# A change to a kernel

A Trainium2 kernel in raw Bass. Each change is traced through the code before it is run; then its result is given, and at the end why.

## The inputs

From the reference program:

~~~python
D_MODEL = 1024
BATCH = 1
SEQ = 1024
DEPTH = 2
GRID_W = 64
Q_BLOCK = 128
HEAD_DIM = 64
EPS = 1e-6
ROPE_THETA = 10000.0
A_HEADS = 8
A_KV_HEADS = 2
A_GROUPS = A_HEADS // A_KV_HEADS
A_Q = A_HEADS * HEAD_DIM
A_KV = A_KV_HEADS * HEAD_DIM
A_OUT = A_Q
B_HEADS = 8
B_NOPE = 64
B_ROPE = 32
B_V = 64
B_Q_LORA = 256
B_KV_LORA = 128
B_OUT = B_HEADS * B_V
C_HEADS = 16
C_KV_HEADS = 4
C_GROUPS = C_HEADS // C_KV_HEADS
C_Q = C_HEADS * HEAD_DIM
C_KV = C_KV_HEADS * HEAD_DIM
WINDOW = 128
EVEN_IN = A_Q + 2 * A_KV + A_OUT + B_Q_LORA + B_KV_LORA + B_ROPE + B_OUT
EVEN_MIX = A_OUT + B_OUT
ODD_IN = C_Q + 2 * C_KV + C_Q
ODD_MIX = C_Q
N_EVEN = (DEPTH + 1) // 2
N_ODD = DEPTH // 2
DEPTH_2 = 1
CHUNK = 64
D_MIX = D_MODEL
D_LRU = D_MIX // 2
LRU_BLOCKS = 8
LRU_BLOCK = D_LRU // LRU_BLOCKS
CONV_WIDTH = 4
LRU_C = 8.0
GLA_HEADS = 4
GLA_DV = (D_MIX - D_LRU) // GLA_HEADS
GLA_DK = GLA_DV // 2
GLA_K = GLA_HEADS * GLA_DK
GLA_V = GLA_HEADS * GLA_DV
GATE_RANK = 16
GATE_TAU = 16.0
def setup_inputs(seed=0):
    out = dict(first_inputs(seed))
    for name, value in second_inputs(seed + 1).items():
        if name != "x":
            out[name + "_2"] = value
    return out
def setup_inputs(seed=0):
    import zlib
    import numpy as np
    out = dict(_drawn_inputs(seed))
    spreads = {}
    factors = {'norm_w': 8.0,
     'a_q_norm': 8.0,
     'a_k_norm': 8.0,
     'b_q_lora_norm': 8.0,
     'b_kv_lora_norm': 8.0,
     'c_sink': 8.0,
     'norm1_2': 2.899,
     'lru_ba_2': 36.326,
     'lru_bi_2': 32.542,
     'gla_b_alpha_2': 8.0,
     'gla_norm_2': 6.818,
     'norm2_2': 4.29,
     'final_norm_2': 7.767,
     'conv_b_2': 3.217}
    for name, (base, spread) in spreads.items():
        noise = np.random.default_rng([zlib.crc32(name.encode()), seed]).standard_normal(out[name].shape)
        drawn = base * np.exp(spread * noise) if base else spread * noise
        out[name] = __import__('jax').numpy.asarray(drawn.astype(out[name].dtype))
    for name, factor in factors.items():
        out[name] = (out[name] * factor).astype(out[name].dtype)
    return out
~~~

## The kernel

This version passes the check below. Parts that the changes do not touch are left out, as marked.

~~~python
from contextlib import ExitStack
import numpy as np
import concourse.bass as bass
from concourse import mybir
F32 = mybir.dt.float32
F32R = mybir.dt.float32r
ALU = mybir.AluOpType
ACT = mybir.ActivationFunctionType
AX_X = mybir.AxisListType.X
P = 128
SEQ = 1024
DM = 1024
TT = SEQ // P
DT = DM // P
HALF = 512
HD = 64
EPS = 1e-6
GRID_W = 64
# ... lines 19 to 33 left out
def shape_constants():
# ... lines 35 to 43 left out
    row, col = tok // GRID_W, tok % GRID_W
# ... lines 45 to 47 left out
    at = angles(tok, B_ROPE)
# ... lines 49 to 56 left out
    at, where = 0, {}
# ... lines 58 to 64 left out
    def up(self, *key, by=1):
        self.n += by
        self.values[key] = self.n
        return self.sem, by
    def landed(self, *key):
        return self.up(*key, by=16)
    def at(self, *key):
        return self.sem, (1 if self.known is None else self.known[key])
# ... lines 73 to 79 left out
    def up(self, *key):
        return self.chain.up(self.name, *key)
    def at(self, *key):
        return self.chain.at(self.name, *key)
def rows(i, n=P):
    return slice(i * n, (i + 1) * n)
def halves(h):
    return slice(h * HALF, (h + 1) * HALF)
def build(nc, d, where, known):
    pe, act, dve, pool, sp = nc.tensor, nc.scalar, nc.vector, nc.gpsimd, nc.sync
# ... lines 90 to 100 left out
    ps = ctx.enter_context(nc.psum_tensor("ps", [P, 8, HALF], F32))
    def pair(b, r=slice(0, P)):
        return ps[r, b:b + 2, :].rearrange("p b n -> p (b n)")
# ... lines 104 to 106 left out
    GS = place("GS", 1.0, [P, 2, DT])
    ONEC = place("ONEC", 1.0625, [P, 1])
    CS = place("CS", 1.09375, [P, DT])
    MS, SR, RC, RC2 = (place(n, 1.125 + 0.03125 * i, [P, TT]) for i, n in enumerate(("MS", "SR", "RC", "RC2")))
# ... lines 111 to 118 left out
    IDENT = place("IDENT", 2.0625, [P, P])
# ... lines 120 to 124 left out
    SQX = place("SQX", 35, [P, 3, SEQ])
# ... lines 126 to 135 left out
    FIRST = Stage(X, SQX, HH, HL)
    LAST = Stage(place("XF", 143.5, [P, DT, SEQ]), place("SQF", 67.25, [P, 3, SEQ]), None, None)
# ... lines 138 to 186 left out
        both = WH[:, s, 0:w.kt, 0:w.out]
# ... lines 188 to 216 left out
    def act_evict(t, dst, func=ACT.Copy, scale=1.0):
        act.wait_ge(*w_used.at(t))
        act.activation(dst, pair(2 * (t % 2), slice(0, tiles[t].out)), func, scale=scale).then_inc(*ev_act.up(t))
# ... lines 220 to 257 left out
    sq_made, sq_summed = signal("sq_made"), signal("sq_summed")
    tok_summed, ms_made, sr_made, rc_made = signal("tok_summed"), signal("ms_made"), signal("sr_made"), signal("rc_made")
    spread_made, spread_turned = signal("spread_made"), signal("spread_turned")
    def act_square(n, f, buffer=None, gain=1.0, made=sq_made, summed=sq_summed, at=FIRST):
        buffer = buffer or at.sq
        if f >= 2:
            act.wait_ge(*summed.at(n, f - 2))
        act.activation(buffer[:, f % 2, :], at.x[:, f, :], ACT.Square, scale=gain).then_inc(*made.up(n, f))
    def act_last_square(n, h, buffer=None, gain=1.0, made=sq_made, summed=sq_summed, at=FIRST):
        buffer, f = buffer or at.sq, DT - 1
        act.wait_ge(*summed.at(n, f - 2))
        act.activation(buffer[:, f % 2, halves(h)], at.x[:, f, halves(h)], ACT.Square, scale=gain).then_inc(*made.up(n, f, h))
    def dve_add_last_square(n, h, buffer=SQX, made=sq_made, summed=sq_summed):
# ... lines 271 to 273 left out
        dve.tensor_tensor(buffer[:, 2, halves(h)], buffer[:, 2, halves(h)], buffer[:, f % 2, halves(h)], ALU.add).then_inc(
            *summed.up(n, f, h))
    def dve_no_squares(n, buffer=SQX, summed=sq_summed):
        dve.memset(buffer[:, 2, :], 0.0).then_inc(*summed.up(n, -1))
    def dve_add_square(n, f, buffer=SQX, made=sq_made, summed=sq_summed):
        dve.wait_ge(*made.at(n, f))
        dve.wait_ge(*summed.at(n, f - 1))
        dve.tensor_tensor(buffer[:, 2, :], buffer[:, 2, :], buffer[:, f % 2, :], ALU.add).then_inc(*summed.up(n, f))
    def pe_stay_awake(n, bank):
        for _ in range(n):
            pe.matmul(ps[:, bank, 0:P], IDENT[:, :], IDENT[:, :], start=True, stop=True)
    def pe_token_sums(n, bank, buffer=SQX, summed=sq_summed, by_halves=True):
        if not by_halves:
            pe.wait_ge(*summed.at(n, DT - 1))
        for t in range(TT):
            if by_halves and t % 4 == 0:
                pe.wait_ge(*summed.at(n, DT - 1, t // 4))
            last = pe.matmul(ps[:, bank, t:t + 1], buffer[:, 2, rows(t)], ONEC[:, 0:1], start=True, stop=True)
        last.then_inc(*tok_summed.up(n))
    def act_root(n):
        act.wait_ge(*ms_made.at(n))
        act.activation(SR[:, :], MS[:, :], ACT.Sqrt).then_inc(*sr_made.up(n))
    def dve_inverse_root(n, sums, out):
        dve.tensor_scalar(MS[:, :], sums, 1.0 / DM, EPS, ALU.mult, ALU.add).then_inc(*ms_made.up(n))
        dve.wait_ge(*sr_made.at(n))
        dve.reciprocal(out[:, :], SR[:, :]).then_inc(*rc_made.up(n))
    def dve_spread(n, rc, at=FIRST, spot=None):
        spot = at.sq[:, 0, :] if spot is None else spot
        dve.wait_ge(*rc_made.at(n))
# ... lines 303 to 305 left out
    def pe_spread(n, at=FIRST, spot=None, bank=6):
# ... lines 307 to 345 left out
    def dve_last_residual(t, gate=None, at=FIRST):
        f = DT - 1
        dve.wait_ge(*w_used.at(t))
        for h in range(2):
            dve.scalar_tensor_tensor(at.x[:, f, halves(h)], ps[:, 2 * (t % 2) + h, :], gate[:, f:f + 1] if gate is not None else 1.0,
                                     at.x[:, f, halves(h)], ALU.mult, ALU.add).then_inc(*(ev_dve.up(t) if h else ev_dve.up(t, 0)))
# ... lines 352 to 382 left out
    col, packs = {}, []
# ... lines 384 to 393 left out
        col[name] = COLB[:, r0 + j:r0 + j + 1]
# ... lines 395 to 405 left out
    def sp_mod_rows(n):
# ... lines 407 to 409 left out
        sp.dma_start(MKW[:, n % 2, :], d["ada_w"][layer, rows(k), part * DM:(part + 1) * DM]).then_inc(*mk_loaded[n % 2].landed(n))
# ... lines 411 to 428 left out
    def dve_mod_part(m):
# ... lines 430 to 432 left out
        dve.tensor_tensor(MOD[:, c], ps[:, 6, 0:DT], col["ada_b"][:, c], ALU.add).then_inc(*mod_made.up("part", m))
# ... lines 434 to 436 left out
    def dve_mod_gain(layer):
        dve.scalar_tensor_tensor(GS[:, layer, :], MOD[:, 24 * layer + 8:24 * layer + 16], 1.0,
                                 col["norm_w"][:, 8 * layer:8 * layer + 8], ALU.add, ALU.mult).then_inc(
            *mod_made.up(layer, "gain"))
        dve.wait_ge(*mod_made.at(layer, "gain"))
    def sp_start():
        sp.dma_start(IDENT[:, :], const("ident")).then_inc(*ident_in.landed())
# ... lines 444 to 449 left out
        for k in range(DT):
            if k >= 4:
                sp.wait_ge(*awk_used.at(k - 4))
            sp.dma_start(AWK[:, k % 4, :], d["ada_w"][0, rows(k), 0:2 * DM]).then_inc(*awk_loaded[k % 4].landed(k))
    def pe_start():
# ... lines 455 to 457 left out
        pe.transpose(ps[:, 4, P:2 * P], PACKB[:, :], IDENT[:, :]).then_inc(*packs_turned.up())
# ... lines 459 to 477 left out
    def act_start():
        for t in range(TT):
# ... lines 480 to 482 left out
            act.activation(SQX[:, t % 2, :], XIN[:, t, :], ACT.Square, accum_out=S1[:, t:t + 1]).then_inc(*sums_made.up(t))
            if t == 2:
                act.wait_ge(*cols_copied.at())
                act.activation(CS[:, :], col["c"], ACT.Silu).then_inc(*cs_made.up())
# ... lines 487 to 506 left out
    def dve_start():
# ... lines 508 to 517 left out
        dve.tensor_scalar(MS[:, :], S1[:, :], 1.0 / DM, EPS, ALU.mult, ALU.add).then_inc(*ms_made.up(0))
        dve_row_block(2)
        dve.wait_ge(*sr_made.at(0))
        dve.reciprocal(RC[:, :], SR[:, :]).then_inc(*rc_made.up(0))
# ... lines 522 to 531 left out
        dve.tensor_tensor(MOD[:, 0:16], ps[:, 4, 0:16], col["ada_b"][:, 0:16], ALU.add).then_inc(*mod_made.up(0, "sum", "first"))
        dve.wait_ge(*mod_made.at(0, "sum", "first"))
# ... lines 534 to 549 left out
    def act_modulate():
        act.wait_ge(*mod_made.at(0, "gain"))
        for f in range(DT):
            if f % 2 == 0:
# ... lines 554 to 556 left out
                act.activation(T1[:, 0, :], XN[:, f, :], ACT.Identity, bias=MOD[:, f:f + 1],
                               scale=GS[:, 0, f:f + 1]).then_inc(*act_scaled.up(f))
# ... lines 559 to 624 left out
    def act_rope_copy(t, r, gain, rows_=slice(0, P), square=True, G=None):
        g = (G if G is not None else RG0)[rows_, (r + 1) % 2, :]
        act.wait_ge(*w_used.at(t))
        if not square:
            act.activation(g, pair(2 * (t % 2), rows_), ACT.Copy, scale=gain).then_inc(*ev_act.up(t))
            return
        act.activation(g, pair(2 * (t % 2), rows_), ACT.Copy, scale=gain).then_inc(*rope_copied.up(r))
        act.activation(RSQ[rows_, r % 2, :], pair(2 * (t % 2), rows_), ACT.Square).then_inc(*ev_act.up(t))
# ... lines 633 to 641 left out
    def dve_rope_norm(r):
        ms, sr, rc = (SMR[:, j, :] for j in range(3))
        dve.tensor_scalar(ms, ps[:, 4, 0:2 * TT], 1.0 / HD, EPS, ALU.mult, ALU.add).then_inc(*rope_ms.up(r))
        dve.wait_ge(*rope_sr.at(r))
        dve.reciprocal(rc, sr).then_inc(*rope_rc.up(r))
# ... lines 647 to 649 left out
    def act_rope_root(r):
        act.wait_ge(*rope_ms.at(r))
        act.activation(SMR[:, 1, :], SMR[:, 0, :], ACT.Sqrt).then_inc(*rope_sr.up(r))
# ... lines 653 to 713 left out
    def act_latent(c):
# ... lines 715 to 717 left out
        act.activation(SQ2[:, c, :], pair(2 * (t % 2)), ACT.Square).then_inc(*ev_act.up(t))
    def act_latent_roots():
        for n in range(2):
            act.wait_ge(*lat_ms.at(n))
            act.activation(SML[:, n, 1, :], SML[:, n, 0, :], ACT.Sqrt).then_inc(*lat_sr.up(n))
# ... lines 723 to 726 left out
    def act_even_proj():
# ... lines 728 to 730 left out
        for j, t in enumerate(EVEN_PROJ):
# ... lines 732 to 762 left out
            elif j == 4:
                act.wait_ge(*w_used.at(t))
                act.activation(RWD[0:B_ROPE, :], pair(2 * (t % 2), slice(B_ROPE, 2 * B_ROPE)), ACT.Copy).then_inc(
# ... lines 766 to 785 left out
    def dve_latent_sums():
# ... lines 787 to 789 left out
        dve.tensor_tensor(S1[:, :], ps[:, 4, 0:TT], S1[:, :], ALU.add).then_inc(*lat_ms.up("both"))
        dve.wait_ge(*lat_ms.at("both"))
        dve.tensor_scalar(SML[:, 0, 0, :], S1[:, :], 1.0 / B_QL, EPS, ALU.mult, ALU.add).then_inc(*lat_ms.up(0))
        dve.wait_ge(*lat_summed.at(2))
        dve.tensor_scalar(SML[:, 1, 0, :], ps[:, 6, 0:TT], 1.0 / B_KVL, EPS, ALU.mult, ALU.add).then_inc(*lat_ms.up(1))
        for n in range(2):
            dve.wait_ge(*lat_sr.at(n))
            dve.reciprocal(SML[:, n, 2, :], SML[:, n, 1, :]).then_inc(*lat_rc.up(n))
# ... lines 798 to 811 left out
    def dve_even_proj():
        dve_modulate()
        dve.tensor_scalar(QKG[:, 0:4], col["a_q_norm"].to_broadcast([P, 4]), HD ** -0.5, None, ALU.mult)
        dve.tensor_copy(QKG[:, 4:5], col["a_k_norm"]).then_inc(*qk_gains.up())
# ... lines 816 to 1006 left out
    def dve_dense(D):
        g = D.tag
        for s in range(N + 6):
# ... lines 1010 to 1022 left out
            if 3 <= s < N + 2 and s % 2 == 1:
# ... lines 1024 to 1028 left out
                dve.reciprocal(RI[:, c], RS[:, c]).then_inc(*ri_done.up(g, pg))
# ... lines 1030 to 1245 left out
    def dve_t_inverse(D, u):
        g = D.tag
        dve.wait_ge(*t_sums.at(g, u))
        dve.reciprocal(D.INV[:, :], ps[:, t_sums_bank(u), :]).then_inc(*t_inverse.up(g, u))
    def add_t_part(eng, D, u, k):
        g = D.tag
        eng.wait_ge(*t_exp.at(g, u, k, 1))
        if k == 1:
# ... lines 1254 to 1257 left out
            first = D.PT[:, 0, :, :]
        else:
# ... lines 1260 to 1262 left out
            first = D.SUM[u % 2][:, :, :]
        eng.tensor_tensor(D.SUM[u % 2][:, :, :], first, D.PT[:, k, :, :], ALU.add).then_inc(
# ... lines 1265 to 1535 left out
    def dve_even_out():
# ... lines 1537 to 1546 left out
        dve.wait_ge(*tok_summed.at(1))
# ... lines 1548 to 1649 left out
        bank = q % 8
# ... lines 1651 to 1665 left out
    def pe_odd_proj():
# ... lines 1667 to 1669 left out
        for q in range(len(O_STEPS)):
            pe_odd_product(q)
            if q < 2:
                pe.wait_ge(*ev_act.at(ODD_KV[2 + q]))
                for t in range(TT):
                    last = pe.transpose(pair(4 + 2 * q)[:, rows(t)], VFC[:, q, rows(t)], IDENT[:, :])
                last.then_inc(*vc_turned.up(q))
    def act_odd_high(o):
        for i in range(2):
# ... lines 1679 to 1685 left out
            c = slice(2 * i, 2 * i + 2)
# ... lines 1687 to 1701 left out
    def act_odd_copies(q):
        j, o = O_STEPS[q]
        act.wait_ge(*od_used.at(q))
        for g, n, sign in O_SHARES[o]:
            if od_sharers(j, g, n)[0] == o:
# ... lines 1707 to 1712 left out
                act.activation(od_out(j, g, n), ps[:, q % 8, :], ACT.Copy, scale=float(sign)).then_inc(*od_copied.up(j, o, g, n))
# ... lines 1714 to 1718 left out
    def act_odd_proj():
# ... lines 1720 to 1724 left out
        act.activation(SP8[:, 0, :], col["lambda"], ACT.Abs).then_inc(*soft.up("abs"))
        act.wait_ge(*soft.at("abs"))
        act.activation(SP8[:, 1, :], SP8[:, 0, :], ACT.Exp, scale=-1.0).then_inc(*soft.up("exp"))
        for i in range(2):
            act_evict(ODD_KV[i], KC[:, i, :], scale=HD ** -0.5)
# ... lines 1730 to 1783 left out
    def dve_odd_sum(o):
        for i in range(2):
            c, e = slice(2 * i, 2 * i + 2), slice(DT // 2 + 2 * i, DT // 2 + 2 * i + 2)
# ... lines 1787 to 1804 left out
    def dve_odd_low(o):
        for i in range(2):
            c = slice(2 * i, 2 * i + 2)
# ... lines 1808 to 1810 left out
    def dve_odd_adds(q):
        j, o = O_STEPS[q]
        for g, n, sign in O_SHARES[o]:
            sharers = od_sharers(j, g, n)
            i = sharers.index(o)
# ... lines 1816 to 1823 left out
    def dve_softplus():
        lam, terms = col["lambda"], 9
# ... lines 1826 to 1828 left out
        dve.reciprocal(SP8[:, 3, :], SP8[:, 2, :]).then_inc(*soft.up("over"))
# ... lines 1830 to 1877 left out
    C_RS, C_RI, C_NM = (place(n, 117.5 + 0.03125 * i, [P, 2, 4]) for i, n in enumerate(("C_RS", "C_RI", "C_NM")))
# ... lines 1879 to 1899 left out
    def pe_c_scores(g):
        i, n = g // TT, g % TT
        lo, hi, _ = window(n)
        w, keys = (hi - lo) * P, slice(lo * P, hi * P)
# ... lines 1904 to 1917 left out
    def pe_c_turn(g):
# ... lines 1919 to 1921 left out
        for k in range(nk):
# ... lines 1923 to 1926 left out
            for e in range(2):
                for p in range(2):
                    last = pe.transpose(ps[:, 4 + k, rows(2 * e + p)], C_PR[g % 2][:, 2 * p + e, rows(3 - nk + k)], IDENT[:, :])
            last.then_inc(*c_turned.up(g, k))
    def pe_c_spread(g):
# ... lines 1932 to 1934 left out
        for p in range(2):
            last = pe.transpose(ps[:, 7, rows(2 + p)], C_RID[g % 2][:, rows(p)], IDENT[:, :])
# ... lines 1937 to 1947 left out
        last = len(O_STEPS)
# ... lines 1949 to 1981 left out
    def dve_c_inverse(g):
# ... lines 1983 to 1985 left out
        dve.reciprocal(C_RI[:, g % 2, :], C_RS[:, g % 2, :]).then_inc(*c_inverse.up(g))
# ... lines 1987 to 2020 left out
    def act_c_raise(g, p, e):
# ... lines 2022 to 2027 left out
        act.activation(C_PR[g % 2][:, hd, c0:WIN + 1], C_SB[:, hd, c0:WIN + 1], ACT.Exp, bias=C_NM[:, g % 2, hd:hd + 1],
                       scale=-1.0, accum_out=C_RS[:, g % 2, hd:hd + 1]).then_inc(*c_raised.up(g, p, e))
# ... lines 2030 to 2098 left out
    def act_raw_high(f):
# ... lines 2100 to 2103 left out
        act.activation(HH[:, f, :], X[:, f, :], ACT.Copy, scale=GAINS[:, f:f + 1]).then_inc(*raw_high.up(f))
# ... lines 2105 to 2108 left out
    def pe_odd_out():
        pe_stay_awake(7, 0)
        pe.wait_ge(*c_mixed.at(NG - 1))
        pe_stay_awake(9, 2 * (ODD_OUT[0] % 2))
# ... lines 2113 to 2115 left out
    def act_odd_out():
        act.wait_ge(*c_mixed.at(NG - 1))
        act_split_mix(1, mix_of)
        def gained(f, h=None):
            gain = col["final_norm"][:, f:f + 1]
            if h is None:
                act_square("gained", f, SQG, gain, sg_made, sg_summed)
            else:
                act_last_square("gained", h, SQG, gain, sg_made, sg_summed)
        for f, t in enumerate(ODD_OUT[:-1]):
            act_high(t + 1)
            act.wait_ge(*ev_dve.at(t))
            act_square(2, f)
# ... lines 2129 to 2140 left out
        act_root("gained")
        act_root(2)
# ... lines 2143 to 2147 left out
    def dve_odd_out():
        dve.wait_ge(*c_mixed.at(NG - 1))
        dve_split_mix(1, mix_of)
        dve_no_squares(2)
        dve_no_squares("gained", SQG, sg_summed)
        dve.tensor_tensor(GAINS[:, :], col["final_norm"], col["norm1"], ALU.mult).then_inc(*gains_made.up())
        dve.wait_ge(*x_back.at(1))
        for f, t in enumerate(ODD_OUT[:-1]):
            dve_residual(t, f, MOD[:, 40:48])
            dve_add_square(2, f)
            dve_add_square("gained", f, SQG, sg_made, sg_summed)
# ... lines 2159 to 2168 left out
        dve.wait_ge(*tok_summed.at("gained"))
        dve.tensor_scalar(RC2[:, :], ps[:, 4, 0:TT], EPS / DM, EPS * EPS, ALU.mult, ALU.add).then_inc(*rc_squared.up())
        dve.wait_ge(*rc_squared.at())
        dve.scalar_tensor_tensor(MS[:, :], ps[:, 5, 0:TT], 1.0 / DM, RC2[:, :], ALU.mult, ALU.add).then_inc(*ms_made.up("gained"))
        dve.wait_ge(*sr_made.at("gained"))
        dve.reciprocal(RC2[:, :], SR[:, :]).then_inc(*rc_made.up("gained"))
        dve_spread("gained", RC2)
        dve_inverse_root(2, ps[:, 4, 0:TT], RC)
        dve_spread(2, RC, spot=SQX[:, 1, :])
        dve.wait_ge(*gains_made.at())
    VT, SS, VG = place("VT", 3, [P, TT, GLA_V]), place("SS", 19, [P, 2, NCH, P]), place("VG", 19, [P, 4, SEQ])
    ZT, INS, LA0 = place("ZT", 35, [P, SEQ]), place("INS", 39, [P, SEQ]), place("LA0", 43, [P, SEQ])
    BD, LX, QG = place("BD", 47, [P, 4, 2, P]), place("LX", 51, [P, 2, SEQ + 3]), place("QG", 51, [P, 2, SEQ])
    CV, RG, INV, AG, E2 = (place(n, 59.25 + 4 * i, [P, SEQ]) for i, n in enumerate(("CV", "RG", "INV", "AG", "E2")))
    IG = place("IG", 103.5, [P, SEQ])
    GATE = place("GATE", 71.25, [P, 2, SEQ])
# ... lines 2185 to 2190 left out
    Q_SCALE = (GLA_K // GLA_HEADS) ** -0.5
    S_PROJ = S_LRU + [S_Z16] + S_KEY + S_VAL + S_QRY + S_GATES
# ... lines 2193 to 2196 left out
    lru_conv, lru_ix, lru_sq, lru_x, lru_h = signal("lru_dve").steps("conv", "ix", "sq", "x", "h")
# ... lines 2198 to 2203 left out
    o_sq, o_sr = signal("o_act").steps("sq", "sr")
    o_moved, o_ms, o_rc, o_spread, o_done, gate_mixed = signal("o_dve").steps("moved", "ms", "rc", "spread", "done", "mixed")
# ... lines 2206 to 2221 left out
    def pe_recurrent(t):
# ... lines 2223 to 2230 left out
        for m in range(2):
            for h in range(2):
                last = pe.matmul(ps[:, 4 + 2 * m + h, :], BD[:, t, m, :], CV[:, halves(h)], start=True, stop=True)
        last.then_inc(*lru_mm.up(t))
    def pe_log_gates():
# ... lines 2236 to 2238 left out
        for f in range(2):
            for h in range(2):
                last = pe.matmul(ps[:, 4 + 2 * f + h, :], WAL[0:32, rows(f)], ZT[0:32, halves(h)], start=True, stop=True)
            last.then_inc(*gla_mm.up(f))
    def pe_turn_keys(f):
        pe.wait_ge(*gla_kd.at(f))
        for t in range(TT):
            last = pe.transpose(pair(4 + 2 * f)[:, rows(t)], T3[f][:, rows(t)], IDENT[:, :])
        last.then_inc(*kd_turned.up(f))
    def pe_turn_values(f):
# ... lines 2249 to 2253 left out
        for t in range(TT):
            last = pe.transpose(pair(4 + 2 * (f % 2))[:, rows(t)], VG[:, f, rows(t)], IDENT[:, :])
# ... lines 2256 to 2283 left out
    def pe_output_sums(hd):
        pe.wait_ge(*o_sq.at(hd))
        pe.wait_ge(*o_moved.at(hd))
        for t in range(TT):
            last = pe.matmul(ps[:, 4 + 2 * (hd % 2), t:t + 1], OS[hd % 2][:, rows(t)], ONEC[:, 0:1], start=True, stop=True)
        last.then_inc(*o_sums.up(hd))
    def pe_output_spread(hd):
        pe.wait_ge(*o_spread.at(hd))
        for t in range(TT):
            last = pe.transpose(pair(4 + 2 * (hd % 2))[:, rows(t)], OS[hd % 2][:, rows(t)], IDENT[:, :])
        last.then_inc(*o_turned.up(hd))
    def pe_second_proj():
# ... lines 2296 to 2315 left out
        first, second = S_PROJ[0], S_PROJ[1]
# ... lines 2317 to 2319 left out
        for k in range(3):
            feature(first, k)
        for k in range(3):
            feature(second, k)
            if k == 1:
                pe_token_sums(2, 4)
            elif k == 2:
                pe_token_sums("gained", 5, SQG, sg_summed)
        for k in range(3, DT):
            feature(first, k)
# ... lines 2330 to 2336 left out
    def act_recurrent(t):
# ... lines 2338 to 2340 left out
        act.activation(RG[:, :], pair(4), ACT.Sigmoid, bias=col["lru_ba"][:, t:t + 1]).then_inc(*lru_r.up(t))
        if t:
            act.wait_ge(*lru_h.at(t - 1))
        act.activation(IG[:, :], pair(6), ACT.Sigmoid, bias=col["lru_bi"][:, t:t + 1]).then_inc(*lru_i.up(t))
        act.wait_ge(*lru_r.at(t))
        act.activation(AG[:, :], RG[:, :], ACT.Exp, scale=NSP[:, 0, t:t + 1])
        act.activation(E2[:, :], RG[:, :], ACT.Exp, scale=NSP[:, 1, t:t + 1]).then_inc(*lru_e.up(t))
        act.wait_ge(*lru_e.at(t))
        act.activation(RG[:, :], RG[:, :], ACT.Tanh, scale=NSP[:, 2, t:t + 1]).then_inc(*lru_th.up(t))
    def act_recurrent_root(t):
        act.wait_ge(*lru_sq.at(t))
        act.activation(RG[:, :], E2[:, :], ACT.Sqrt).then_inc(*lru_rt.up(t))
    def act_log_gates():
        for f in range(2):
            act.wait_ge(*gla_mm.at(f))
            act.activation(LA[f][:, :], pair(4 + 2 * f), ACT.Identity, bias=col["b_alpha"][:, f:f + 1]).then_inc(*gla_z.up(f))
    def act_log_sigmoid(f):
# ... lines 2358 to 2360 left out
        act.activation(T3[f][:, :], T3[f][:, :], ACT.Exp, scale=-1.0).then_inc(*gla_exp.up(f))
        act.wait_ge(*gla_exp.at(f))
        act.activation(T3[f][:, :], T3[f][:, :], ACT.Ln, bias=1.0).then_inc(*gla_ln.up(f))
    def act_decay(f):
        act.wait_ge(*gla_left.at(f))
        end = BC[:, :].rearrange("p (c t) -> p c t", t=CHUNK)[:, :, CHUNK - 1:CHUNK]
        act.activation(DEC[:, f, :].unsqueeze(2), end, ACT.Exp, scale=1.0 / GATE_TAU).then_inc(*gla_dec.up(f))
        act.activation(T3[f][:, :], T3[f][:, :], ACT.Exp, scale=1.0 / GATE_TAU).then_inc(*gla_decay.up(f))
# ... lines 2369 to 2372 left out
    def act_output_squares(hd):
# ... lines 2374 to 2376 left out
        act.activation(OS[hd % 2][:, :], pair(4 + 2 * (hd % 2)), ACT.Square).then_inc(*o_sq.up(hd))
    def act_output_root(hd):
        act.wait_ge(*o_ms.at(hd))
        act.activation(SM[:, hd % 2, 1, :], SM[:, hd % 2, 0, :], ACT.Sqrt).then_inc(*o_sr.up(hd))
# ... lines 2381 to 2431 left out
    def dve_evict_scaled(j):
        t = S_PROJ[j]
        dst, scale = (GATE[:, j % 2, :], 1.0) if j >= 13 else (QG[:, j - 11, :], Q_SCALE) if j >= 11 else (VG[:, j - 7, :], 1.0) \
            if j >= 7 else (KG[:, j - 5, :], 1.0) if j >= 5 else (ZT[0:32, :], 1.0) if j == 4 else (LX[:, j % 2, 3:SEQ + 3], 1.0)
        r = slice(0, 32) if j == 4 else slice(0, P)
# ... lines 2437 to 2451 left out
        dve.scalar_tensor_tensor(dst, pair(2 * (t % 2), r), scale, INV[r, :], ALU.mult, ALU.mult).then_inc(*ev_dve.up(t))
    def dve_conv(t):
        w = col["conv_w"]
# ... lines 2455 to 2457 left out
        dve.tensor_scalar(CV[:, :], LX[:, t % 2, 3:SEQ + 3], w[:, 12 + t:13 + t], col["conv_b"][:, t:t + 1], ALU.mult,
# ... lines 2459 to 2506 left out
    def dve_output_move(hd):
        dve.wait_ge(*o_sq.at(hd))
        dve.tensor_scalar(MIX[:, 4 + hd, :], pair(4 + 2 * (hd % 2)), col["gla_norm"], None, ALU.mult).then_inc(*o_moved.up(hd))
    def dve_output_norm(hd):
        small = SM[:, hd % 2, :, :]
        dve.wait_ge(*o_sums.at(hd))
        dve.tensor_scalar(small[:, 0, :], ps[:, 4 + 2 * (hd % 2), 0:TT], 1.0 / P, EPS, ALU.mult, ALU.add).then_inc(*o_ms.up(hd))
        dve.wait_ge(*o_sr.at(hd))
        dve.reciprocal(small[:, 2, :], small[:, 1, :]).then_inc(*o_rc.up(hd))
# ... lines 2516 to 2532 left out
    def dve_second_proj():
# ... lines 2534 to 2541 left out
        for f in range(DT):
            dve.scalar_tensor_tensor(X[:, f, :], X[:, f, :], col["final_norm"][:, f:f + 1], SCALE, ALU.mult,
# ... lines 2544 to 2577 left out
    def sp_second_out():
# ... lines 2579 to 2581 left out
        sp.dma_start(LAST.x[:, 0:2, :], d["spill"][:, 0:2, :]).then_inc(*x_first.landed())
        sp.dma_start(LAST.x[:, 2:DT, :], d["spill"][:, 2:DT, :]).then_inc(*x_back.landed(2))
        for t in S_OUT[2:]:
            sp_weights(t)
    def pe_second_out():
        for f, t in enumerate(S_OUT):
            pe_tile(t, HM, LM, made=(lambda k: m_low.at(2, k)) if f == 0 else None)
        pe_stay_awake(8, 4)
        pe_token_sums(3, 4, LAST.sq)
        pe_stay_awake(5, 5)
        pe_spread(3, LAST)
        pe_stay_awake(13, 0)
    def act_second_out():
# ... lines 2595 to 2598 left out
        act_out_tiles(S_OUT, 3, more, at=LAST)
        act_root(3)
# ... lines 2601 to 2604 left out
    def dve_second_out():
        dve_no_squares(3, LAST.sq)
        for f, t in enumerate(S_OUT):
# ... lines 2608 to 2613 left out
            dve_residual(t, f, at=LAST)
            dve_add_square(3, f, LAST.sq)
        dve_last_residual(t, at=LAST)
        for h in range(2):
            dve_add_last_square(3, h, LAST.sq)
        dve.wait_ge(*tok_summed.at(3))
        dve_inverse_root(3, ps[:, 4, 0:TT], RC)
        dve_spread(3, RC, LAST)
    NPAIR, NPROD, RING, HK, NPLAIN = D_FF // P, 7, 6, DT // 2, 2
# ... lines 2623 to 2635 left out
    OW = place("OW", 131.5, [P, DM])
# ... lines 2637 to 2643 left out
    ow_loaded, ow_high, ow_low = signal("ow_loaded"), signal("ow_high"), signal("ow_low")
    a_high, a_low, y_done, y_added = signal("a_high"), signal("a_low"), signal("y_done"), signal("y_added")
    LAST_Y, N1, N2 = NPAIR - 2, halves(0), halves(1)
    def buffers(j):
        return A_OW[1 if j == NPAIR - 1 else 0]
# ... lines 2649 to 2655 left out
    CHUNKS = slice(0, 2), slice(2, 4)
# ... lines 2657 to 2673 left out
    def sp_ffn():
        sp_pair(0)
        for j in range(NPAIR):
            if j:
                sp_pair(j)
                sp.wait_ge(*ow_low.at(j - 1))
# ... lines 2680 to 2705 left out
    def dve_block(f):
        c, i = divmod(f, HK)
        dve.scalar_tensor_tensor(RAW[c][:, :, i, :], LAST.x[:, f, :].rearrange("p (n t) -> p n t", n=2), col["norm2"][:, f:f + 1],
# ... lines 2709 to 2778 left out
    def pe_ffn_out(j, n, first=True, last=True):
        ah, al, owh, owl = buffers(j)
        if n == 0:
            pe.wait_ge(*ow_low.at(j))
            pe.wait_ge(*a_high.at(j, last_half(j)))
        for m, (w, x) in enumerate(((owh, ah), (owl, ah), (owh, al))):
            if n == 0 and m == 2:
                pe.wait_ge(*a_low.at(j, last_half(j)))
            for h in range(2):
                done = pe.matmul(ps[:, 4 + 2 * (n % 2) + h, :], w[:, rows(n)], x[:, halves(h)], start=(first and m == 0),
                                 stop=(last and m == 2))
        return done
    def pe_y_free(r, n):
        if n >= 2:
            pe.wait_ge(*y_added.at(r, n - 2))
        elif r:
            pe.wait_ge(*y_added.at(r - 1, n + DT - 2))
    def pe_y(r, n):
        pe_y_free(r, n)
        pe_ffn_out(r, n).then_inc(*y_done.up(r, n))
    def pe_ffn():
        for k in range(DT - 2):
            for g in range(2):
                pe_plain(0, g, k)
        for g in range(2):
            for k in range(DT - 2, DT):
                pe_plain(0, g, k)
        for j in range(1, NPLAIN):
            for o in range(4):
                for k in range(HK * (o % 2), HK * (o % 2 + 1)):
                    pe_plain(j, o // 2, k)
                pe_y(j - 1, 2 * o)
                pe_y(j - 1, 2 * o + 1)
        for j in range(NPLAIN, NPAIR):
            for o in range(NPROD):
                pe_product(j, o)
# ... lines 2815 to 2834 stand in the diff
            act.wait_ge(*y_done.at(j - 1, DT - 1))
        act.activation(buffers(j)[0][:, halves(h)], CU[:, halves(h)], ACT.Copy).then_inc(*a_high.up(j, h))
    def act_copy_products(j, o):
        act.wait_ge(*ws_used.at(at_use(j, o)))
        for i, dst in enumerate({M3: (CG[:, N2], CU[:, N2]), M5: (CG[:, N1],), M2: (CU[:, N1],)}[o]):
            act.wait_ge(*(product_made if o == M5 or i == 0 and o == M3 else a_low).at(j - 1, last_half(j - 1)))
            act.activation(dst, ps[:, BANK[o], :], ACT.Copy).then_inc(*m_copied.up(j, o, i))
    def act_out_high(j):
        act.wait_ge(*ow_loaded.at(j))
        if j == NPAIR - 1:
            act.wait_ge(*ws_used.at(at_use(j, M5)))
        elif j:
            act.wait_ge(*y_done.at(j - 1, DT - 1))
        act.activation(buffers(j)[2][:, :], OW[:, :], ACT.Copy).then_inc(*ow_high.up(j))
    def act_silu(j):
        act.wait_ge(*ws_used.at(at_use(j, 1)))
        if j:
            act.wait_ge(*product_made.at(j - 1, 1))
        act.activation(CG[:, :], pair(0), ACT.Silu).then_inc(*silu_made.up(j))
    def act_silu_half(j, h):
        act.wait_ge(*m_added.at(j, "3+5" if h else "gate"))
        act.activation(CG[:, halves(h)], CG[:, halves(h)], ACT.Silu).then_inc(*silu_made.up(j, h))
    def act_ffn():
        for f in range(DT):
            act_block_high(f)
            if f in (3, 4):
                act_weight_high(1, f - 3)
        act_out_high(0)
        act_silu(0)
        act_weight_high(1, 2)
# ... lines 2865 to 2902 left out
    def pool_out_low(j):
        pool.wait_ge(*ow_high.at(j))
        pool.tensor_tensor(buffers(j)[3][:, :], OW[:, :], buffers(j)[2][:, :].bitcast(F32), ALU.subtract).then_inc(*ow_low.up(j))
# ... lines 2906 to 2932 left out
    def dve_add(j, name, after, dst, a, b, op=ALU.add, copied=None, waits=()):
# ... lines 2934 to 2940 left out
        bank = [ps[:, b, :] for b in range(4)]
# ... lines 2942 to 2959 left out
    def dve_product(j, h):
        if j < NPLAIN:
            dve.wait_ge(*silu_made.at(j))
            dve.wait_ge(*ws_used.at(at_use(j, 3)))
            dve.tensor_tensor(CU[:, halves(h)], ps[:, 2 + h, :], CG[:, halves(h)], ALU.mult).then_inc(*product_made.up(j, h))
        else:
            dve.wait_ge(*silu_made.at(j, h))
            dve.wait_ge(*m_added.at(j, ("2+4", "value")[h]))
            dve.tensor_tensor(CU[:, halves(h)], CU[:, halves(h)], CG[:, halves(h)], ALU.mult).then_inc(*product_made.up(j, h))
    def dve_a_low(j, h):
        dve.wait_ge(*a_high.at(j, h))
        dve.tensor_tensor(buffers(j)[1][:, halves(h)], CU[:, halves(h)], buffers(j)[0][:, halves(h)].bitcast(F32),
                          ALU.subtract).then_inc(*a_low.up(j, h))
    def dve_y(r, n):
        dve.wait_ge(*y_done.at(r, n))
        dve.tensor_tensor(LAST.x[:, n, :], pair(4 + 2 * (n % 2)), LAST.x[:, n, :], ALU.add).then_inc(*y_added.up(r, n))
    def dve_ffn():
# ... lines 2977 to 2980 left out
            if f:
                dve_block_low(f - 1)
        dve_operand_sum(M3)
        dve_operand_sum(M4)
        dve_operand_low(M3)
        for j in range(NPLAIN):
            if j:
                dve_operand_sum(M1)
                for n in range(DT):
                    dve_y(j - 1, n)
                    if n == 1:
                        dve_operand_sum(M6)
                    elif n == 3:
                        dve_operand_low(M6)
            dve_product(j, 0)
            dve_product(j, 1)
            dve_a_low(j, 0)
            dve_a_low(j, 1)
        dve_operand_low(M4)
        for j in range(NPLAIN, NPAIR):
            for o in range(1, NPROD):
                dve_after(j, o)
                if j <= LAST_Y and o <= 4:
                    dve_y(j - 1, 2 * o - 2)
                    dve_y(j - 1, 2 * o - 1)
                if j == NPLAIN:
                    if o == M5:
                        dve_operand_low(M1)
                    elif o == M2:
# ... lines 3010 to 3072 stand in the diff
        sp_b_proj()
        sp_even_out()
        sp_odd_proj()
        sp_odd_out()
        sp_second_proj()
        sp_second_out()
        sp_ffn()
        sp_end()
    def tensor_engine():
        pe_start()
        pe_even_proj()
        pe_attention_a()
        pe_b_proj()
        pe_attention_b()
        pe_even_out()
        pe_odd_proj()
        pe_attention_c()
        pe_odd_out()
        pe_second_proj()
        pe_second_out()
        pe_ffn()
        pe_end()
    def scalar_engine():
        act_start()
        act_even_proj()
        act_attention_a()
        act_b_proj()
        act_attention_b()
        act_even_out()
        act_odd_proj()
# ... lines 3103 to 3146 left out
def kernel(**inputs):
# ... lines 3148 to 3152 left out
    def program(known):
        nc = bacc.Bacc("TRN2", target_bir_lowering=False, num_devices=1)
        d = {name: nc.dram_tensor(f"in_{name}", a.shape, F32, kind="ExternalInput").ap() for name, a in arrays.items()}
        d["out"] = nc.dram_tensor("out_x", (1, SEQ, DM), F32, kind="ExternalOutput").ap()
# ... lines 3157 to 3163 left out
~~~

## The check

Each version is built for the chip and then run in the instruction-level simulator with its race detector on. The run must end, and the outputs must be finite and agree with the reference within bounds. A version can fail by a data race, a semaphore race, a deadlock, NaN or inf, wrong values, a read of memory that it has not written, or a refusal by the build. The simulator fills memory that was never written with NaN and refuses most reads of bytes that still belong to an earlier tile.

## Change 1, to the kernel above

~~~diff
--- before.py
+++ after.py
@@ -2815,20 +2815,6 @@
                 if j <= LAST_Y and 1 <= o <= 4:
                     pe_y(j - 1, 2 * o - 2)
                     pe_y(j - 1, 2 * o - 1)
-        r = LAST_Y
-        for n in range(2):
-            pe_y_free(r, n)
-            pe_ffn_out(r, n, last=False)
-        for n in range(DT):
-            if n >= 2:
-                pe_y_free(r, n)
-                pe_ffn_out(r, n, last=False)
-            pe_ffn_out(r + 1, n, first=False).then_inc(*y_done.up(r, n))
-            if n >= 2:
-                for t in range(2):
-                    pe_end_turn(t, n - 2)
-        for t in range(2):
-            pe_end_turn(t, DT - 2)
     def act_a_high(j, h):
         act.wait_ge(*product_made.at(j, h))
         if 1 <= j < NPAIR - 1:
@@ -3010,63 +2996,160 @@
                         dve_operand_sum(M7)
                     elif o == M6:
                         dve_operand_low(M7)
-        for n in range(DT):
-            dve_y(LAST_Y, n)
-            if n == 0:
-                dve_no_squares(4, LAST.sq)
-            else:
-                dve_add_square(4, n - 1, LAST.sq)
     OUT = place("OUT", 3, [P, TT, DM])
     XG = place("XG", 175.5, [P, DT, SEQ])
     stored, out_turned = signal("stored"), signal("out_turned")
     x_gained, out_act = signal("end_act").steps("gained", "out")
     out_dve = signal("out_dve")
-    PAIRS = (0, 2, 6, 4)
+    PAIRS = (0, 2, 4, 6, 0, 2, 0, 2)
+    ORDER = [(n, h) for h in (1, 0) for n in range(DT)]
+    NBANK, SUMS = 3, 7
     def out_scaled(t):
         return (out_act if t % 2 else out_dve).at(t)
     def sp_end():
         out_rows = d["out"][0].rearrange("(t p) n -> t p n", p=P)
-        for t in range(TT):
+        for t in (4, 5, 6, 7, 0, 1, 2, 3):
             sp.wait_ge(*out_scaled(t))
             sp.dma_start(out_rows[t], OUT[:, t, :]).then_inc(*stored.landed(t))
-        sp.wait_ge(*stored.at(TT - 1))
+        sp.wait_ge(*stored.at(3))
+    def last_bank(n, h):
+        return 4 + ORDER.index((n, h)) % NBANK
+    def pe_last_pair(j, n, h, first=True, last=True):
+        ah, al, owh, owl = buffers(j)
+        if n == 0:
+            pe.wait_ge(*ow_low.at(j))
+            pe.wait_ge(*a_high.at(j, h))
+        for m, (w, x) in enumerate(((owh, ah), (owl, ah), (owh, al))):
+            if n == 0 and m == 2:
+                pe.wait_ge(*a_low.at(j, h))
+            done = pe.matmul(ps[:, last_bank(n, h), :], w[:, rows(n)], x[:, halves(h)], start=(first and m == 0),
+                             stop=(last and m == 2))
+        return done
+    def pe_last_start(i):
+        n, h = ORDER[i]
+        pe.wait_ge(*(y_added.at(LAST_Y, *ORDER[i - NBANK]) if i >= NBANK else y_added.at(LAST_Y - 1, DT - 1)))
+        pe_last_pair(LAST_Y, n, h, last=False)
+    def pe_last_out(i):
+        n, h = ORDER[i]
+        if i >= NBANK:
+            pe_last_start(i)
+        pe_last_pair(LAST_Y + 1, n, h, first=False).then_inc(*y_done.up(LAST_Y, n, h))
     def pe_end_turn(t, f):
-        pe.wait_ge(*x_gained.at(f))
-        return pe.transpose(pair(PAIRS[t % 4])[:, rows(f)], XG[:, f, rows(t)], IDENT[:, :])
+        pe.wait_ge(*x_gained.at(f, t // 4))
+        return pe.transpose(pair(PAIRS[t])[:, rows(f)], XG[:, f, rows(t)], IDENT[:, :])
+    def pe_half_sums(h):
+        pe.wait_ge(*sq_summed.at(4, DT - 2, h))
+        pe.wait_ge(*sq_made.at(4, DT - 1, h))
+        for t in range(4 * h, 4 * h + 4):
+            for i, slot in enumerate((2, (DT - 1) % 2)):
+                last = pe.matmul(ps[:, SUMS, t:t + 1], LAST.sq[:, slot, rows(t)], ONEC[:, 0:1], start=(i == 0), stop=(i == 1))
+        last.then_inc(*tok_summed.up(4, h))
+    def pe_whole_turn(t, free):
+        pe.wait_ge(*free)
+        for f in range(DT):
+            last = pe_end_turn(t, f)
+        last.then_inc(*out_turned.up(t))
     def pe_end():
-        pe.wait_ge(*y_added.at(LAST_Y, DT - 2))
-        pe_stay_awake(10, 5)
-        for t in range(2):
+        for i in range(NBANK):
+            pe_last_start(i)
+        for n in range(DT):
+            pe_last_out(n)
+            if n >= 2:
+                for t in (4, 5):
+                    pe_end_turn(t, n - 2)
+        for n in range(DT):
+            pe_last_out(DT + n)
+            if n == 0:
+                for t in (4, 5):
+                    pe_end_turn(t, DT - 2)
+            elif n == 1:
+                pe_half_sums(1)
+                for t in (4, 5):
+                    pe_end_turn(t, DT - 1).then_inc(*out_turned.up(t))
+            elif n in (4, 5):
+                pe_whole_turn(n + 2, out_scaled(n))
+        for t in (0, 1):
+            pe.wait_ge(*out_scaled(t + 6))
+            for f in range(DT - 1):
+                pe_end_turn(t, f)
+        pe_half_sums(0)
+        for t in (0, 1):
             pe_end_turn(t, DT - 1).then_inc(*out_turned.up(t))
-        pe_token_sums(4, 4, LAST.sq, by_halves=False)
-        for t in range(2, TT):
-            if t == 2:
-                pe.wait_ge(*y_added.at(LAST_Y, DT - 1))
-            elif t == 3:
-                pe.wait_ge(*ms_made.at(4))
-            else:
-                pe.wait_ge(*out_scaled(t - 4))
-            for f in range(DT):
-                last = pe_end_turn(t, f)
-            last.then_inc(*out_turned.up(t))
+        pe_whole_turn(2, y_added.at(LAST_Y, DT - 1, 0))
+        pe_whole_turn(3, ms_made.at(4, 0))
+    def act_last_block(n, h):
+        act.wait_ge(*y_added.at(LAST_Y, n, h))
+        if n >= 2:
+            act.wait_ge(*sq_summed.at(4, n - 2, h))
+        act.activation(LAST.sq[:, n % 2, halves(h)], LAST.x[:, n, halves(h)], ACT.Square).then_inc(*sq_made.up(4, n, h))
+        act.activation(XG[:, n, halves(h)], LAST.x[:, n, halves(h)], ACT.Copy, scale=col["final2"][:, n:n + 1]).then_inc(
+            *x_gained.up(n, h))
+    def act_half_root(h):
+        c = slice(4 * h, 4 * h + 4)
+        act.wait_ge(*ms_made.at(4, h))
+        act.activation(SR[:, c], MS[:, c], ACT.Sqrt).then_inc(*sr_made.up(4, h))
+    def act_scaled_out(t):
+        act.wait_ge(*rc_made.at(4, t // 4))
+        act.wait_ge(*out_turned.at(t))
+        act.activation(OUT[:, t, :], pair(PAIRS[t]), ACT.Copy, scale=RC[:, t:t + 1]).then_inc(*out_act.up(t))
     def act_end():
-        for f in range(DT):
-            act.wait_ge(*y_added.at(LAST_Y, f))
-            act_square(4, f, at=LAST)
-            act.activation(XG[:, f, :], LAST.x[:, f, :], ACT.Copy, scale=col["final2"][:, f:f + 1]).then_inc(*x_gained.up(f))
-        act_root(4)
-        act.wait_ge(*rc_made.at(4))
-        for t in range(1, TT, 2):
-            act.wait_ge(*out_turned.at(t))
-            act.activation(OUT[:, t, :], pair(PAIRS[t % 4]), ACT.Copy, scale=RC[:, t:t + 1]).then_inc(*out_act.up(t))
+        for n in range(DT):
+            act_last_block(n, 1)
+        for n in range(DT):
+            act_last_block(n, 0)
+            if n == 1:
+                act_half_root(1)
+            elif n == 2:
+                act_scaled_out(5)
+            elif n == 5:
+                act_scaled_out(7)
+        act_half_root(0)
+        act_scaled_out(1)
+        act_scaled_out(3)
+    def dve_last_y(n, h):
+        dve.wait_ge(*y_done.at(LAST_Y, n, h))
+        dve.tensor_tensor(LAST.x[:, n, halves(h)], ps[:, last_bank(n, h), :], LAST.x[:, n, halves(h)], ALU.add).then_inc(
+            *y_added.up(LAST_Y, n, h))
+    def dve_half_square(f, h):
+        total = LAST.sq[:, 2, halves(h)]
+        dve.wait_ge(*sq_made.at(4, f, h))
+        if f:
+            dve.wait_ge(*sq_summed.at(4, f - 1, h))
+            dve.tensor_tensor(total, total, LAST.sq[:, f % 2, halves(h)], ALU.add).then_inc(*sq_summed.up(4, f, h))
+        else:
+            dve.tensor_copy(total, LAST.sq[:, 0, halves(h)]).then_inc(*sq_summed.up(4, f, h))
+    def dve_half_mean(h):
+        c = slice(4 * h, 4 * h + 4)
+        dve.wait_ge(*tok_summed.at(4, h))
+        dve.tensor_scalar(MS[:, c], ps[:, SUMS, c], 1.0 / DM, EPS, ALU.mult, ALU.add).then_inc(*ms_made.up(4, h))
+    def dve_half_inverse(h):
+        c = slice(4 * h, 4 * h + 4)
+        dve.wait_ge(*sr_made.at(4, h))
+        dve.reciprocal(RC[:, c], SR[:, c]).then_inc(*rc_made.up(4, h))
+    def dve_scaled_out(t):
+        dve.wait_ge(*rc_made.at(4, t // 4))
+        dve.wait_ge(*out_turned.at(t))
+        dve.tensor_scalar(OUT[:, t, :], pair(PAIRS[t]), RC[:, t:t + 1], None, ALU.mult).then_inc(*out_dve.up(t))
     def dve_end():
-        dve_add_square(4, DT - 1, LAST.sq)
-        dve.wait_ge(*tok_summed.at(4))
-        dve_inverse_root(4, ps[:, 4, 0:TT], RC)
-        dve.wait_ge(*rc_made.at(4))
-        for t in range(0, TT, 2):
-            dve.wait_ge(*out_turned.at(t))
-            dve.tensor_scalar(OUT[:, t, :], pair(PAIRS[t % 4]), RC[:, t:t + 1], None, ALU.mult).then_inc(*out_dve.up(t))
+        for n in range(DT):
+            dve_last_y(n, 1)
+            if n:
+                dve_half_square(n - 1, 1)
+        for n in range(DT):
+            dve_last_y(n, 0)
+            if n:
+                dve_half_square(n - 1, 0)
+            if n == 1:
+                dve_half_mean(1)
+            elif n == 2:
+                dve_half_inverse(1)
+                dve_scaled_out(4)
+            elif n == 5:
+                dve_scaled_out(6)
+        dve_half_mean(0)
+        dve_half_inverse(0)
+        dve_scaled_out(0)
+        dve_scaled_out(2)
     def sync_engine():
         sp_start()
         sp_even_proj()
~~~

### Trace

1. Inventory, in diff order.
 - `pe_ffn` loses its tail: the LAST_Y and LAST_Y+1 output products, with `pe_y_free` and first turns.
 - `dve_ffn` loses `dve_y(LAST_Y, n)`, `dve_no_squares(4, ...)` and the whole-row square adds.
 - `PAIRS` becomes (0,2,4,6,0,2,0,2); new `ORDER`, `NBANK=3`, `SUMS=7`.
 - `sp_end` stores tiles 4–7, then 0–3, and waits on `stored.at(3)`.
 - New PE helpers: halved last products in banks 4–6, sums in bank 7, turns in banks 0–7.
 - New ACT helpers: squares, XG, half root, scaled OUT.
 - New DVE helpers: halved adds into LAST.x, halved squares in LAST.sq, MS/RC halves, scaled OUT.

2. Banks of the last products. `last_bank` is `4 + ORDER.index((n, h)) % NBANK`. Index 0 is (0,1) in bank 4, index 1 in bank 5, index 2 in bank 6, index 3 in bank 4, index 8 = (0,0) in bank 6, index 15 = (7,0) in bank 4. Who used banks 4–7 last? The pair LAST_Y-1: its n=6 in 4,5 and n=7 in 6,7. `pe_last_start(0..2)` waits `y_added.at(LAST_Y - 1, DT - 1)`, the last of those DVE reads; DVE does reach n=7, since o=4 calls `dve_y(j - 1, 7)` at j=LAST_Y. For i=3 the wait is on index 0, the prior reader of bank 4; for i=15 it is on index 12, also bank 4. The bank is free before each start.

3. Accumulation. The LAST_Y part has start at m=0 and no stop; the LAST_Y+1 part has no start. Three groups are open at once, in banks 4, 5 and 6. The Trainium skill's PSUM page says a start clears the bits of one bank over the quadrants written, so open groups in separate banks do not clear each other. Turns go to banks 0–3 meanwhile. The sums are right.

4. Operand waits. At n=0 `pe_last_pair` waits `ow_low.at(j)`, `a_high.at(j, h)` and, before m=2, `a_low.at(j, h)`. The old code waited on `last_half(j)` because it read both halves; now only `x[:, halves(h)]` is read. Does half 0 get its own wait? Index 8 has n=0, h=0 and repeats both waits, for LAST_Y and for LAST_Y+1. Weights ow are whole, waited at index 0. Closed for either order of the halves.

5. DVE and ACT buffers. `dve_last_y(n, h)` waits `y_done`, reads one PSUM bank and one SBUF half, and raises `y_added`. ACT waits that before squaring and making XG. Slot n%2 is rewritten at n=2 after `sq_summed.at(4, 0, h)`, at n=7 after `sq_summed.at(4, 5, h)`. Nothing zeroes slot 2 now; `dve_half_square(0, h)` fills it with a `tensor_copy`, so the first add at f=1 reads written bytes. Squares 0–6 are added there; square 7 stays in slot 1 and `pe_half_sums` adds it by a second matmul with `start=(i == 0)`. All eight are counted once, and the waits are `sq_summed(4, 6, h)` and `sq_made(4, 7, h)`.

6. Bank 7. Do per-column starts harm earlier columns? Each column's two matmuls are adjacent, and a start clears bits, not data, so finished columns keep their sums. Half 1 writes columns 4–7; half 0 writes 0–3 later. Could the later PE write meet DVE's read of half 1? `dve_half_mean(1)` is at n=1; half 0's sums wait `sq_summed(4, 6, 0)`, raised at DVE n=7, behind it in DVE's FIFO. ACT's own pass through `sr_made` also follows that read. It closes.

7. Turn banks. Tiles 4 and 5 write banks 0–3 first, after `x_gained(0, 1)`. The last product readers there are DVE and ACT work in `dve_ffn` and `act_ffn`, ahead of `dve_last_y` and `act_last_block` on their queues. Tile 6 (banks 0,1) waits `out_scaled(4)`, tile 7 `out_scaled(5)`, tile 0 `out_scaled(6)`, tile 1 `out_scaled(7)`. Tile 2 (banks 4,5) waits `y_added(LAST_Y, 7, 0)`, after DVE's reads of indices 13 and 15. Tile 3 (banks 6,7) waits `ms_made(4, 0)`: bank 7 has been read, and bank 6's index 14 earlier. Each tile receives f=0..7: for tiles 4 and 5, six in the first loop, f=6 at n=0, f=7 at n=1.

8. Can the queues wait in a ring? Second half:
 - PE n=1 posts sums(1) and tiles 4, 5; that needs ACT block (7,1) and DVE square (6,1), both from the first half.
 - DVE n=1 takes the mean; ACT after (1,0) takes the root; DVE n=2 inverts and scales tile 4; ACT after (2,0) scales tile 5.
 - PE n=4 turns tile 6 after out_scaled(4), having already posted y for n=2, 3, 4. PE n=5 posts y(5,0) before turning 7.
 - DVE n=5 needs y(5,0) and tile 6; ACT n=5 needs tile 7. PE n=6 needs index 11, DVE n=3.
 - The tail: sums(0) after DVE n=7 and ACT n=7; tiles 0 and 1 finish, tile 2, then mean(0) frees tile 3; inverse(0) frees the scales.
 No ring.

9. Semaphores. `out_turned` rises 4,5,6,7,0,1,2,3 on PE; `out_dve` 4,6,0,2; ACT's chain carries `x_gained` and `out`. Each has one incrementing engine and the recorded value follows issue order. `stored` gets eight DMAs and the only wait is on the last key, tile 3, the full 128. The Trainium skill's warning about DMAs sharing one semaphore concerns intermediate counts; the full count is safe.

10. Per-token scale. Reads of `RC[:, t:t + 1]` on both engines follow `rc_made.at(4, t // 4)`; the halves of MS, SR and RC are disjoint columns. PSUM is read by ACT and DVE only, and all new outputs are fp32. `tensor_scalar` has one PSUM input, as does `dve_last_y`'s add. The operands are legal.

11. Memory that OUT overlays. OUT spans 3 to 35 KiB; tile 5 is at 23 KiB. Previously it was written after every output product; now tiles 4–7 are written while PE still reads `buffers(j)` for half 0. Is either A_OW set within 19–35 KiB? Its placement is left out. Printed live tensors are clear: LAST.sq 67.25–79.25, LAST.x 143.5–175.5, XG 175.5–207.5. The second set appears to reuse space freed after M5 (`ws_used.at(at_use(j, M5))`), whose address is not printed. No printed line puts it under OUT.

12. Weighing. Banks, accumulation, squares, waits and queue order all close on printed lines. The riskiest new access is the early OUT write during the half-0 products, resting on unprinted placement; next is tile 3 in bank 7, closed by `ms_made.at(4, 0)`. The forecast is a pass, with a data race as the remaining possibility.

Verdict before the run: it passes the check (chance of passing: 77 in 100).

### Result

The version passed the check. It also gave the right result on a Trainium2 chip.

## Why change 1 passed

A near version failed with a data race:

~~~text
PsumBankConflict: PSUM bank conflict (core 0): PE WRITE(ps) and the earlier DVE READ(ps) both use PSUM bank 4, partitions 0-31, and nothing orders them: the earlier instruction is DVE instruction #1787 and engine PE is only synchronized with DVE instructions through #1784.
Prior Instruction I-21300 : DVE TensorTensor wait:S[y_done]>=173 out=[dt.float32@XF_85_set+4096:[[8192, 128], [1, 512]]] in=[dt.float32@ps_set+2048:[[4096, 128], [1, 512]], dt.float32@XF_85_set+4096:[[8192, 128], [1, 512]]] op=AluOpType.add  update:S[y_added]++1
[cut]
~~~

From that version to this one:

~~~diff
--- before.py
+++ after.py
@@ -3002,5 +3002,5 @@
     x_gained, out_act = signal("end_act").steps("gained", "out")
     out_dve = signal("out_dve")
-    PAIRS = (0, 2, 4, 6)
+    PAIRS = (0, 2, 4, 6, 0, 2, 0, 2)
     ORDER = [(n, h) for h in (1, 0) for n in range(DT)]
     NBANK, SUMS = 3, 7
@@ -3037,5 +3037,5 @@
     def pe_end_turn(t, f):
         pe.wait_ge(*x_gained.at(f, t // 4))
-        return pe.transpose(pair(PAIRS[t % 4])[:, rows(f)], XG[:, f, rows(t)], IDENT[:, :])
+        return pe.transpose(pair(PAIRS[t])[:, rows(f)], XG[:, f, rows(t)], IDENT[:, :])
     def pe_half_sums(h):
         pe.wait_ge(*sq_summed.at(4, DT - 2, h))
@@ -3092,5 +3092,5 @@
         act.wait_ge(*rc_made.at(4, t // 4))
         act.wait_ge(*out_turned.at(t))
-        act.activation(OUT[:, t, :], pair(PAIRS[t % 4]), ACT.Copy, scale=RC[:, t:t + 1]).then_inc(*out_act.up(t))
+        act.activation(OUT[:, t, :], pair(PAIRS[t]), ACT.Copy, scale=RC[:, t:t + 1]).then_inc(*out_act.up(t))
     def act_end():
         for n in range(DT):
@@ -3130,5 +3130,5 @@
         dve.wait_ge(*rc_made.at(4, t // 4))
         dve.wait_ge(*out_turned.at(t))
-        dve.tensor_scalar(OUT[:, t, :], pair(PAIRS[t % 4]), RC[:, t:t + 1], None, ALU.mult).then_inc(*out_dve.up(t))
+        dve.tensor_scalar(OUT[:, t, :], pair(PAIRS[t]), RC[:, t:t + 1], None, ALU.mult).then_inc(*out_dve.up(t))
     def dve_end():
         for n in range(DT):
~~~

The easiest place to break is where the turned tiles reuse banks while half-0 products still cycle through banks 4–6. The table `PAIRS = (0, 2, 4, 6, 0, 2, 0, 2)` puts tile 6 in banks 0 and 1, which `pe_whole_turn(n + 2, out_scaled(n))` frees through `out_scaled(4)`, and tile 7 in banks 2 and 3, freed by `out_scaled(5)`. Banks 4 and up receive only tiles 2 and 3, after `y_added.at(LAST_Y, DT - 1, 0)` and `ms_made.at(4, 0)`.

The near version indexed `(0, 2, 4, 6)` by `t % 4`, so tile 6 went to banks 4 and 5. The named DVE read is `ps_set+2048` into `XF_85_set+4096`: bank 4 and feature 4, half 0, which is `ORDER` index 12. At `n == 4` PE has just posted that product; its waits reach only earlier adds and `out_scaled(4)`, none of which covers this add. The message does not name the PE instruction, but the differing lines move only tiles 6 and 7, and of these only tile 6 was in bank 4; the next product in bank 4, index 15, waits for this add first. So the write is tile 6's transpose.

The rule is the checker's message together with the Trainium skill's PSUM page: two engines on one bank and quadrant must be ordered.

The trace in hindsight. The forecast was right. Step 7 decided it: "Tile 6 (banks 0,1) waits `out_scaled(4)`", with tiles 2 and 3 kept back from banks 4–7 until the product reads are done. Step 2's bank cycle supplies the other half.



Step 11 rested on the left-out placement of `A_OW`; its words "appears to reuse space" were a guess. The passing simulator run settles that doubt for the checker, and the right result on the chip agrees. The omitted line still does not show the address.

To carry over. When a change starts transposes into PSUM while accumulation groups are still cycling through banks, list each tile's banks against each group's last reader. A wait that frees another bank pair does not order the write unless it also covers that last reader.
